# A change to a kernel

A Trainium2 kernel in raw Bass. Each change is traced through the code before it is run; then its result is given, and at the end why.

## The inputs

From the reference program:

~~~python
D_MODEL = 1024
BATCH = 1
SEQ = 256
DEPTH = 1
DEC_BATCH = 8
DEC_SEQ = 1
PAST_LEN = 1024
PAGE_SIZE = 128
N_HEADS_A = 8
HEAD_DIM_A = 64
MOBA_BLOCK = 256
MOBA_TOPK = 3
N_HEADS_B = 4
HEAD_DIM_B = 64
V_DIM_B = 2 * HEAD_DIM_B
WIDTH_A = N_HEADS_A * HEAD_DIM_A
WIDTH_B = N_HEADS_B * 2 * HEAD_DIM_B
D_IN = 3 * WIDTH_A + 3 * WIDTH_B + 2 * D_MODEL
D_FF = 2816
N_MOD = 9
Q_BLOCK = 128
RMS_EPS = 1e-6
kernel_name = "hybrid_moba_diffattn_macaron_step"
~~~

The reference program's inputs, by name, type and shape:

~~~text
x_prompt: float32 [1, 256, 1024]
x_sample: float32 [8, 1, 1024]
cache_k_moba: float32 [1, 80, 128, 8, 64]
cache_v_moba: float32 [1, 80, 128, 8, 64]
cache_k_diff: float32 [1, 80, 128, 4, 128]
cache_v_diff: float32 [1, 80, 128, 4, 128]
page_table: int32 [8, 8]
c_prompt: float32 [1, 1024]
c_sample: float32 [8, 1024]
w_ada: float32 [1, 1024, 9216]
b_ada: float32 [1, 9216]
norm_ffn1: float32 [1, 1024]
ffn1_w_gate: float32 [1, 1024, 2816]
ffn1_w_up: float32 [1, 1024, 2816]
ffn1_w_down: float32 [1, 2816, 1024]
norm_mix: float32 [1, 1024]
w_in: float32 [1, 1024, 5120]
qn_moba: float32 [1, 64]
kn_moba: float32 [1, 64]
qn_diff: float32 [1, 64]
kn_diff: float32 [1, 64]
lambda_q1: float32 [1, 64]
lambda_k1: float32 [1, 64]
lambda_q2: float32 [1, 64]
lambda_k2: float32 [1, 64]
subln_diff: float32 [1, 128]
w_branch_moba: float32 [1, 512, 1024]
w_branch_diff: float32 [1, 512, 1024]
w_out: float32 [1, 1024, 1024]
norm_ffn2: float32 [1, 1024]
ffn2_w_gate: float32 [1, 1024, 2816]
ffn2_w_up: float32 [1, 1024, 2816]
ffn2_w_down: float32 [1, 2816, 1024]
~~~

## The kernel

This version passes the check below. Parts that the changes do not touch are left out, as marked.

~~~python
from contextlib import ExitStack
import numpy as np
import concourse.bass as bass
from concourse import mybir
F32 = mybir.dt.float32
F32R = mybir.dt.float32r
I32 = mybir.dt.int32
ALU = mybir.AluOpType
ACT = mybir.ActivationFunctionType
AX = mybir.AxisListType
P = 128
D = 1024
KC = D // P
TP = 256
TS = 8
T = TP + TS
FF = 2816
FC = FF // P
NPAIR = FC // 2
# ... lines 20 to 22 left out
NPG = PAST // PAGE
NPHYS = 80
EPS = 1e-6
LAM_INIT = 0.2
# ... lines 27 to 33 stand in the diff
W_QKV, W_GATE, W_BR, W_OUT = 34, 46, 54, 58
W_FF2, W_DN2 = 62, 84
ADA_PRO = 4
def stream_plan():
    plan = []
    ada = lambda c: [("ada", c, 0), ("ada", c, 1)]
    for c in range(ADA_PRO):
# ... lines 41 to 57 stand in the diff
    for name, w in (("ident", 128), ("blockdiag", 128), ("ones", 128), ("half", 2), ("sel9", 9), ("sel8", 8), ("perm", 128),
                    ("negslope", 1), ("pageslope", 8), ("coef1", 1), ("coeflam", 1), ("rowA", 1), ("tri", 16),
                    ("dist", 384), ("distrow", 128), ("maskA", 512), ("maskB", 512)):
        CW[name] = (at, w)
        at += w
    return at
# ... lines 64 to 66 left out
def constants():
# ... lines 68 to 71 left out
    put("ident", np.eye(P))
    put("blockdiag", p[:, None] // 64 == p[None] // 64)
    put("ones", 1.0)
    put("half", np.stack([p < 64, p >= 64], 1))
# ... lines 76 to 89 left out
    d0 = np.where(k[None, :128] <= p[:, None], p[:, None] - k[None, :128], BIG)
    d1 = np.where(k[None] <= p[:, None] + 128, p[:, None] + 128 - k[None], BIG)
# ... lines 92 to 99 left out
class Chain:
    def __init__(self, eng, sem):
        self.eng, self.sem, self.base, self.n = eng, sem, 0, 0
    def link(self, ins):
        ins.then_inc(self.sem, 1)
        self.n += 1
        self.eng.wait_ge(self.sem, self.base + self.n)
    def enter(self, i, first, per):
        self.base, self.n, self.per = self.n + (i - first) * per, 0, per
        self.at = self.base
    def leave(self, before, count):
        assert self.n == self.per
        self.base, self.n = 0, before + count * self.per
def build(nc, A, O):
    ctx = ExitStack()
    with ctx:
        at = [((nc.sbuf_base + 31) // 32) * 32]
        end = nc.sbuf_usable_end
        def place(name, shape, dt=F32, where=None):
            size = int(np.prod(shape[1:])) * 4
            where = where if where is not None else at
            h = nc.alloc_sbuf_tensor_at(name, shape, dt, offset=where[0])
            where[0] = (where[0] + size + 31) // 32 * 32
            assert where[0] <= end, (name, where[0], end)
            return h
# ... lines 125 to 140 stand in the diff
        tmps = place("tmps", [P, 2, TS])
        region = at[0]
        r = [region]
        ahi = place("ahi", [P, FC, T], F32R, r)
        alo = place("alo", [P, FC, T], F32R, r)
        sil = place("sil", [P, 2, T], where=r)
        act = place("act", [P, 2, T], where=r)
        yst = place("yst", [P, 2, D], where=r)
        ysts = place("ysts", [TS, D], where=r)
        r = [region]
        xtok = place("xtok", [P, 2, D], where=r)
        xtoks = place("xtoks", [TS, D], where=r)
# ... lines 153 to 159 stand in the diff
        vtoks = place("vtoks", [TS, D], where=r)
        gT = place("gT", [P, 2 * KC, T], where=r)
        stat = place("stat", [P, 64], where=r)
        sall_at = r[0]
        sall = place("sall", [P, NPG, RW], where=r)
        area = r[0]
        qpad = [place(f"qpad{s}", [P, KC, 64], where=[sall_at + s * KC * 64 * 4]) for s in range(2)]
        r = [area]
        vT = place("vT", [P, 2, T], where=r)
        kst = place("kst", [P, 2, 256], where=r)
        ksts = place("ksts", [TS, 256], where=r)
        sqb = place("sqb", [P, 2, T], where=r)
        r = [area]
        kTs = [[place(f"kTs{a}{s}", [P, 512], where=r) for s in range(2)] for a in "AB"]
        r = [area]
        prob = place("prob", [P, PAST], where=r)
        b0 = place("b0", [P, P], where=r)
        ecur = place("ecur", [P, P], where=r)
        dcur = place("dcur", [TS, RW], where=r)
        plog = [place(f"plog{h}", [P, 384], where=r) for h in range(2)]
        pts_at = r[0]
        r = [area]
        om = place("om", [P, 2, 512], where=r)
        r = [pts_at]
        pts = [place(f"pts{h}", [P, 384], where=r) for h in range(2)]
        ncur = place("ncur", [P, 1], where=r)
        ev0 = place("ev0", [P, P], where=r)
        r = [area]
        osq = place("osq", [P, 4, T], where=r)
        bank = ctx.enter_context(nc.psum_tensor("bank", [P, 8, 512], F32))
        def C(name, lo=0, hi=None):
            a, w = CW[name]
            return const[:, a + lo:a + (w if hi is None else hi)]
        ident = C("ident")
        s_raw = [sem(f"raw_landed{s}") for s in range(SLOTS)]
        s_rows, s_crow, s_x, s_const = sem("rows_landed"), sem("crow_landed"), sem("x_landed"), sem("const_landed")
        s_hi, s_lo, s_gemm = sem("hi_ready"), sem("lo_ready"), sem("gemm_done")
# ... lines 197 to 208 left out
        s_turn, s_tok, s_rowout = sem("kv_turned"), sem("kv_tokens_ready"), sem("kv_rows_stored")
        s_qpad, s_kTp = sem("q_padded"), [sem(f"k_turned{a}") for a in "AB"]
        s_kv = [[sem(f"kv_landed{a}{s}") for s in range(KVS)] for a in "AB"]
        s_kTs, s_kS = [sem(f"k_turned_ready{a}") for a in "AB"], [sem(f"k_scored{a}") for a in "AB"]
        s_ncur = sem("own_scores_ready")
        s_sig, s_sigend = sem("gate_out"), sem("last_gates_ready")
        s_ecur, s_cur = sem("current_products"), sem("current_scores")
# ... lines 216 to 218 left out
        s_pv, s_pvd, s_om, s_ext = sem("v_used"), sem("sample_out"), sem("sample_masked"), sem("sample_extracted")
# ... lines 220 to 232 left out
        def ff_block(w, i):
            return km(w)[:, :, bass.ds(i * 256, 256)]
        def fixed_block(n):
            for first, w in ((W_DN1, down_w[0]), (W_DN2, down_w[1])):
                if first <= n < first + 12:
                    cb, third = divmod(n - first, 3)
                    k1 = min(FC, 8 * third + 8)
                    return km(w)[:, 8 * third:k1, cb * 256:cb * 256 + 256], k1 - 8 * third, 256
            if W_QKV <= n < W_BR:
                c = (n - W_QKV) * 256
                return km(A["w_in"])[:, :, c:c + 256], KC, 256
            if W_BR <= n < W_OUT:
                w = A["w_branch_diff"] if n >= W_BR + 2 else A["w_branch_moba"]
                c = (n - W_BR) % 2 * 512
                return km(w)[:, :, c:c + 512], 4, 512
            c = (n - W_OUT) * 256
            return km(A["w_out"])[:, :, c:c + 256], KC, 256
        def half_view(tensor, key, t):
            n = key[1]
            nk, w = (KC, 256) if W_FF1 <= n < W_DN1 or W_FF2 <= n < W_DN2 else fixed_block(n)[1:]
            return tensor[:, 0:nk * w].rearrange("p (k n) -> p k n", k=nk)[:, :, t * w // 2:(t + 1) * w // 2]
        def half_done(n, t):
# ... lines 255 to 270 stand in the diff
                eng.wait_ge(s_pv, 2 * (prev - 16) + ab + 1)
            load_half(eng, ab, (CACHE_K if use < 16 else CACHE_V)[ab], s, half, use)
        def chunk_of(ab, g):
            return (g + 2 * ab) % 4
        def turned_chunk(eng, ab, s, g, copy):
            eng.wait_ge(s_kTp[ab], NPG * s + g + 1)
            if NPG * s + g >= 2:
                eng.wait_ge(s_kS[ab], NPG * s + g - 1)
            copy(kTs[ab][g % 2][:, :], bank[:, 2 + 2 * (g % 2) + ab, :]).then_inc(s_kTs[ab], 1)
        def gate(eng, s, func):
            eng.wait_ge(s_gemm, half_done(W_GATE + s, 1))
            b = 2 if s == 7 else 0
            nc.scalar.activation(gT[:, 2 * s:2 * s + 2, :], bank[:, b:b + 2, 0:T], func).then_inc(s_sig, 1)
# ... lines 284 to 292 stand in the diff
                    sp.wait_ge(s_lo, half_done(prev[1], 1) + 2 * shift)
            def load_ada(c, half, key, shift=0):
                slot_free(key, shift)
                src = A["w_ada"][0].rearrange("(k p) n -> p k n", p=P)[:, 4 * half:4 * half + 4, bass.ds(c * 512, 512)]
                s = slot_of(key)
                sp.dma_start(raw[s][:, :].rearrange("p (k n) -> p k n", k=4), src).then_inc(s_raw[s], 16)
            def load_w(n):
                src, nk, w = fixed_block(n)
                slot_free(("w", n))
                s = slot_of(("w", n))
                sp.dma_start(raw[s][:, 0:nk * w].rearrange("p (k n) -> p k n", k=nk), src).then_inc(s_raw[s], 16)
            def load_ff(w, i, key, shift=0):
                slot_free(key, shift)
                s = slot_of(key)
                sp.dma_start(raw[s][:, :].rearrange("p (k n) -> p k n", k=KC), ff_block(w, i)).then_inc(s_raw[s], 16)
            for c in range(ADA_PRO):
                for half in range(2):
                    load_ada(c, half, ("ada", c, half))
            def ff1_step(i, first, rate):
                d = i - first if rate else 0
                load_ff(gate_w[0], i, ("w", W_FF1 + 2 * first), 2 * d)
                load_ada(ADA_PRO + i, 0, ("ada", ADA_PRO + first, 0), d)
                load_ada(ADA_PRO + i, 1, ("ada", ADA_PRO + first, 1), d)
                load_ff(up_w[0], i, ("w", W_FF1 + 2 * first + 1), 2 * d)
# ... lines 317 to 339 stand in the diff
                kv_load(sp, 0, 2 * s + KVS + 1)
            for n in range(W_BR + 3, W_BR + 6):
                load_w(n)
            for use in range(2 * TS + KVS, 4 * TS):
                kv_load(sp, 0, use)
            for n in range(W_BR + 6, W_FF2):
                load_w(n)
            def ff2_pair(i, key_pair, d):
                load_ff(gate_w[1], i, ("w", W_FF2 + 2 * key_pair), 2 * d)
                load_ff(up_w[1], i, ("w", W_FF2 + 2 * key_pair + 1), 2 * d)
            ff2_pair(0, 0, 0)
            ff2_pair(1, 1, 0)
            with sp.Fori(1, NPAIR // 2) as i:
                ff2_pair(2 * i, 2, 2 * (i - 1))
                ff2_pair(2 * i + 1, 3, 2 * (i - 1))
            ff2_pair(NPAIR - 1, NPAIR - 1, 0)
            for u in range(12):
                load_w(W_DN2 + u)
            for cb in range(4):
                sp.wait_ge(s_ys, 2 * (cb + 1))
                sp.dma_start(O["y_prompt"][0].rearrange("(a p) d -> p a d", p=P)[:, :, cb * 256:cb * 256 + 256],
                             yst[:, :, cb * 256:cb * 256 + 256]).then_inc(s_yout, 16)
                sp.dma_start(O["y_sample"][:, 0, cb * 256:cb * 256 + 256], ysts[:, cb * 256:cb * 256 + 256]).then_inc(s_yout, 16)
            sp.wait_ge(s_yout, 16 * 8)
            sp.wait_ge(s_rowout, 16 * 16)
        @block.gpsimd
# ... lines 366 to 372 stand in the diff
                ab, kind, p = u // 6, u % 6 // 2, u % 2
                if kind == 0:
                    continue
                turned += 1
                pool.wait_ge(s_tok, 2 * turned)
                c0 = 256 * p
                name = ("k", "v")[kind - 1] + ("_moba", "_diff")[ab]
                dst = O[name + "_prompt"][0, 0].rearrange("(a p) h d -> p a (h d)", p=P)[:, :, c0:c0 + 256]
                dsts = O[name + "_sample"][0, :, 0].rearrange("s h d -> s (h d)")[:, c0:c0 + 256]
                f0 = 512 * ab + c0
                src = kst[:, :, :] if kind == 1 else vtok[:, :, f0:f0 + 256]
# ... lines 384 to 390 stand in the diff
            a.dma_start(rows[:, :], A["params"]).then_inc(s_rows, 16)
            a.dma_start(crow[:, :], A["c_rows"]).then_inc(s_crow, 16)
            a.dma_start(xtok[:, :, :], A["x_prompt"][0].rearrange("(a p) d -> p a d", p=P)).then_inc(s_x, 16)
            a.dma_start(xtoks[:, :], A["x_sample"][:, 0, :]).then_inc(s_x, 16)
            def hi(n, t, key=None, d=0):
                key = key or ("w", n)
                s = slot_of(key)
                a.wait_ge(s_raw[s], landed(key) + 16 * d)
                if not (isinstance(n, int) and n < 2):
                    recut = isinstance(n, int) and n in (W_BR, W_BR + 1, W_OUT, W_OUT + 1)
                    a.wait_ge(s_gemm, half_done(n, 1 if recut else t) - 4)
                nc.scalar.activation(half_view(whi[key[1] % 2], key, t), half_view(raw[s], key, t), ACT.Copy).then_inc(s_hi, 1)
            def ada_row(c):
                a.wait_ge(s_ada, c + 1)
                if not (isinstance(c, int) and c == 0):
                    a.wait_ge(s_sel, c)
                nc.scalar.activation(adarow[:, :], bank[:, 4, :], ACT.Copy).then_inc(s_adarow, 1)
            def squares(cb, ready, count):
                a.wait_ge(ready, count)
                nc.scalar.activation(work[:, 2 * cb:2 * cb + 2, :], x[:, 2 * cb:2 * cb + 2, :], ACT.Square).then_inc(s_sq, 1)
            def root(ap, ready, count, done):
                a.wait_ge(ready, count)
# ... lines 413 to 418 left out
            def silu(i, base, pairs):
                a.wait_ge(s_gemm, half_done(base + 2 * i, 1))
# ... lines 421 to 423 left out
            def act_hi(i, pairs):
                a.wait_ge(s_act, pairs + i + 1)
                nc.scalar.activation(ahi[:, bass.ds(2 * i, 2), :], act[:, :, :], ACT.Copy).then_inc(s_ahi, 1)
            def ff_turn(i, base, pairs, key_i, d, ada):
# ... lines 428 to 430 left out
                if ada:
                    ada_row(ADA_PRO + i)
# ... lines 433 to 443 left out
            for c in range(ADA_PRO):
                ada_row(c)
# ... lines 446 to 452 left out
            with a.Fori(1, NPAIR - 1) as i:
                ff_turn(i, W_FF1, 0, 1, i - 1, True)
            ff_turn(NPAIR - 1, W_FF1, 0, NPAIR - 1, 0, True)
            def y_out(cb):
                a.wait_ge(s_yT, cb + 1)
                nc.scalar.activation(yst[:, :, cb * 256:cb * 256 + 256], bank[:, 4, :].rearrange("p (a n) -> p a n", a=2), ACT.Copy).then_inc(s_ys, 1)
# ... lines 459 to 466 stand in the diff
                        squares((m - 11) // 6, s_xup, (m - 11) // 6 + 1)
                    hi(first + m // 2, m % 2)
# ... lines 469 to 475 stand in the diff
                n = W_QKV + u
                ab, kind, p = u // 6, u % 6 // 2, u % 2
                hi(n + 1, 1)
# ... lines 479 to 486 stand in the diff
                src = bank[:, b:b + 2, 0:T]
                if kind < 2:
                    dst = (qT, kT)[kind]
# ... lines 490 to 498 left out
                if kind > 0:
                    toks += 1
            for s in range(TS):
# ... lines 502 to 508 left out
                if s < 6:
                    hi(W_GATE + s + 1, 1)
                    hi(W_GATE + s + 2, 0)
                if s == 6:
                    hi(W_GATE + 7, 1)
            hi(W_BR, 0)
            hi(W_BR, 1)
            gate(a, 6, ACT.Copy)
            hi(W_BR + 1, 0)
            hi(W_BR + 1, 1)
# ... lines 519 to 530 left out
            nc.scalar.activation(sall[:, :, 0:P], bank[:, 6:8, :].rearrange("p a (g r) -> p (a g) r", g=4), ACT.Copy).then_inc(s_pTs, 1)
            a.wait_ge(s_dps, 1)
            nc.scalar.activation(dcur[:, 0:P], bank[0:TS, 3, 0:P], ACT.Copy).then_inc(s_dcur, 1)
# ... lines 534 to 554 left out
            for m in range(4, 10):
                hi(W_BR + m // 2, m % 2)
            a.wait_ge(s_mix, 1)
            nc.scalar.activation(ahi[:, 0:4, :], gT[:, 0:4, :], ACT.Copy).then_inc(s_ahi, 1)
            hi(W_OUT + 1, 0)
            hi(W_OUT + 1, 1)
            a.wait_ge(s_mix, 2)
            nc.scalar.activation(ahi[:, 4:8, :], gT[:, 4:8, :], ACT.Copy).then_inc(s_ahi, 1)
            for m in range(4, 11):
                if m in (6, 8, 10):
                    squares((m - 6) // 2, s_xup, 5 + (m - 6) // 2)
                hi(W_OUT + m // 2, m % 2)
# ... lines 567 to 570 left out
            with a.Fori(0, NPAIR // 2) as i:
                ff_turn(2 * i, W_FF2, NPAIR, 0, i, False)
                ff_turn(2 * i + 1, W_FF2, NPAIR, 1, i, False)
            ff_turn(NPAIR - 1, W_FF2, NPAIR, NPAIR - 1, 0, False)
            down(W_DN2, False)
# ... lines 576 to 578 left out
        def _(v):
            ch = Chain(v, s_vch)
            dve = nc.vector
            def lo(n, t, key=None, d=0):
                key = key or ("w", n)
                s = slot_of(key)
                v.wait_ge(s_raw[s], landed(key) + 16 * d)
                v.wait_ge(s_hi, half_done(n, t))
                dve.tensor_tensor(half_view(wlo[key[1] % 2], key, t), half_view(raw[s], key, t), half_view(whi[key[1] % 2], key, t).bitcast(F32),
                                  ALU.subtract).then_inc(s_lo, 1)
            def mod_add(c):
                v.wait_ge(s_sel, c + 1)
                b = par[:, bass.ds(R_BADA + 4 * c, 4)].unsqueeze(2).broadcast_to([P, 4, 9])
                dve.tensor_tensor(mod[:, bass.ds(4 * c, 4), :], bank[:, 5, 0:36].rearrange("p (t m) -> p t m", t=4), b, ALU.add).then_inc(s_mod, 1)
# ... lines 593 to 600 left out
            def norm_rows(t):
# ... lines 602 to 604 left out
                ch.link(dve.tensor_tensor(ws, x[:, :, TP:T], rstd[:, 0:1, TP:T].broadcast_to([P, KC, TS]), ALU.mult))
# ... lines 606 to 620 left out
            def act_mul(i, base, pairs):
                v.wait_ge(s_sil, pairs + i + 1)
                v.wait_ge(s_gemm, half_done(base + 2 * i + 1, 1))
                dve.tensor_tensor(act[:, :, :], sil[:, :, :], bank[:, 2:4, 0:T], ALU.mult).then_inc(s_act, 1)
            def act_lo(i, ahis):
                v.wait_ge(s_ahi, ahis + i + 1)
                dve.tensor_tensor(alo[:, bass.ds(2 * i, 2), :], act[:, :, :], ahi[:, bass.ds(2 * i, 2), :].bitcast(F32), ALU.subtract).then_inc(s_alo, 1)
            def ff_turn(i, base, pairs, ahis, key_i, d, ada):
# ... lines 629 to 635 left out
                if ada:
                    mod_add(ADA_PRO + i)
# ... lines 638 to 656 left out
            dve.tensor_scalar(misc[:, 2:4], C("half"), misc[:, 0:1], None, ALU.mult).then_inc(s_par, 1)
# ... lines 658 to 670 left out
            for c in range(ADA_PRO):
                mod_add(c)
            v.wait_ge(s_mod, ADA_PRO)
# ... lines 674 to 679 left out
            with v.Fori(1, NPAIR - 1) as i:
                ff_turn(i, W_FF1, 0, 0, 1, i - 1, True)
            ff_turn(NPAIR - 1, W_FF1, 0, 0, NPAIR - 1, 0, True)
            def down(first, gate, ada):
                for m in range(3, 27 if ada else 24):
                    if ada and m == 4:
                        v.wait_ge(s_mod, 6)
                        ch.link(dve.tensor_scalar(mod[:, 2 * KC:3 * KC, :], mod[:, 2 * KC:3 * KC, :], 0.5, None, ALU.mult))
                        v.wait_ge(s_mod, 10)
                        coefficients(1, R_N2)
                    if m in (10, 16, 22):
# ... lines 691 to 705 stand in the diff
                if nk > 1:
                    v.wait_ge(s_qk, nk - 1)
                ch.link(dve.tensor_scalar(rstd[:, :, :], bank[:, 6:8, 0:T], 1.0 / 64, EPS, ALU.mult, ALU.add))
                dve.reciprocal(rstd[:, :, :], rstd[:, :, :]).then_inc(s_nvar, 1)
            def head_norm(u):
                ab, kind, p = u // 6, u % 6 // 2, u % 2
                v.wait_ge(s_nrstd, nk)
                dst = (qT, kT)[kind][:, 4 * ab + 2 * p:4 * ab + 2 * p + 2, :]
                g = 8 + 2 * kind + ab
                dve.scalar_tensor_tensor(out=dst, in0=dst, scalar=misc[:, g:g + 1], in1=rstd[:, :, :], op0=ALU.mult, op1=ALU.mult).then_inc(s_qk, 1)
            def tokens(u):
                ab, kind, p = u // 6, u % 6 // 2, u % 2
                v.wait_ge(s_turn, tk)
                f0 = 512 * ab + 256 * p
                if kind == 1 and tk > 1:
                    v.wait_ge(s_rowout, 32 * (tk - 1))
                dst = kst[:, :, :] if kind == 1 else vtok[:, :, f0:f0 + 256]
                dsts = ksts[:, :] if kind == 1 else vtoks[:, f0:f0 + 256]
                dve.tensor_copy(dst, bank[:, 4, :].rearrange("p (a n) -> p a n", a=2)).then_inc(s_tok, 1)
                dve.tensor_copy(dsts, bank[0:TS, 5, 0:256]).then_inc(s_tok, 1)
            for u in range(13):
                if u < 12:
                    lo(W_QKV + u + 1, 1)
                w = (u - 1) % 6 // 2
# ... lines 730 to 747 stand in the diff
            ch.link(ins)
            def pad_q(s):
                if s >= 2:
                    for ab in range(2):
                        v.wait_ge(s_kS[ab], NPG * (s - 1))
                for h in range(2):
                    ins = dve.tensor_scalar(qpad[s % 2][:, :, 30 + h], qT[:, :, TP + s], C("half", h, h + 1), None, ALU.mult)
# ... lines 755 to 760 left out
            for ab in range(2):
                for h in range(2):
                    ins = dve.tensor_scalar(ev0[:, :].rearrange("p (m s a h) -> p m s a h", m=4, s=TS, a=2)[:, :, :, ab, h], prod[:, 4 * ab:4 * ab + 4, :],
                                            C("half", h, h + 1), None, ALU.mult)
            ins.then_inc(s_ecur, 1)
            v.wait_ge(s_mod, ADAC)
# ... lines 767 to 771 left out
            for s in range(TS):
                for g in range(NPG):
                    turned_chunk(v, 1, s, g, dve.tensor_copy)
                    if g == 2 and 1 <= s < TS - 1:
                        pad_q(s + 1)
                if s < 6:
                    lo(W_GATE + s + 1, 1)
                    lo(W_GATE + s + 2, 0)
                if s == 6:
                    lo(W_GATE + 7, 1)
            for ab in range(2):
                v.wait_ge(s_kS[ab], NPG * TS)
# ... lines 784 to 806 left out
            lo(W_BR, 0)
            lo(W_BR, 1)
# ... lines 809 to 816 left out
            dve.memset(sall[:, :, P:RW], 0.0).then_inc(s_diag, 1)
            lo(W_BR + 1, 0)
            lo(W_BR + 1, 1)
# ... lines 820 to 831 left out
            for c in range(KC):
                for h in range(2):
# ... lines 834 to 840 left out
                    for seg, (e0, e1) in enumerate(((0, 128), (128, 384))):
# ... lines 842 to 855 left out
            v.wait_ge(s_ext, TS)
# ... lines 857 to 868 left out
            for q in range(4):
                ab, half = q // 2, q % 2
# ... lines 871 to 873 left out
                v.wait_ge(s_gemm, half_done(W_BR + q, 1))
                if q == 0:
                    v.wait_ge(s_sig, TS)
# ... lines 877 to 886 left out
            for half in range(2):
                v.wait_ge(s_ahi, NPAIR + half + 1)
                v.wait_ge(s_mix, half + 1)
                dve.tensor_tensor(alo[:, 4 * half:4 * half + 4, :], gT[:, 4 * half:4 * half + 4, :], ahi[:, 4 * half:4 * half + 4, :].bitcast(F32),
                                  ALU.subtract).then_inc(s_alo, 1)
            for m in range(2, 11):
                if m in (6, 8, 10):
                    cb = (m - 6) // 2
                    v.wait_ge(s_gemm, half_done(W_OUT + cb, 1))
                    x_update(2 * (cb % 2), 2 * cb, 5)
                lo(W_OUT + m // 2, m % 2)
            v.wait_ge(s_gemm, half_done(W_OUT + 3, 1))
# ... lines 899 to 901 left out
            with v.Fori(0, NPAIR // 2) as i:
                ff_turn(2 * i, W_FF2, NPAIR, NPAIR + 2, 0, i, False)
                ff_turn(2 * i + 1, W_FF2, NPAIR, NPAIR + 2, 1, i, False)
            ff_turn(NPAIR - 1, W_FF2, NPAIR, NPAIR + 2, NPAIR - 1, 0, False)
            down(W_DN2, 8, False)
        @block.tensor
        def _(pe):
            mm = nc.tensor.matmul
            def product(b, slot, k, w, col, xh, xl, start, stop):
# ... lines 911 to 913 left out
                mm(out, wh, xh, start=start, stop=False)
                mm(out, wh, xl, start=False, stop=False)
                return mm(out, wl, xh, start=False, stop=stop)
            def block_half(b, n, parity, half, xh, xl, nk=KC, w=256, k0=0, first=True, last=True, chunks=None):
                pe.wait_ge(s_lo, half_done(n, half))
                per = w // P // 2
                for t in range(half * per, half * per + per):
                    for k in range(nk):
                        if chunks and t == 0:
                            pe.wait_ge(chunks[0], chunks[1](k))
                        ins = product(b + t, parity, k, w, t * P, xh[:, k0 + k, :], xl[:, k0 + k, :], first and k == 0, last and k == nk - 1)
                ins.then_inc(s_gemm, 1)
            def ada(c, key_c=None, d=0):
                key_c = c if key_c is None else key_c
                if not (isinstance(c, int) and c == 0):
                    pe.wait_ge(s_adarow, c)
                for half in range(2):
                    key = ("ada", key_c, half)
                    s = slot_of(key)
                    pe.wait_ge(s_raw[s], landed(key) + 16 * d)
                    for j in range(4):
                        ins = mm(bank[32 * j:32 * j + 32, 4, :], csilu[:, 4 * half + j, :], raw[s][:, 512 * j:512 * j + 512], start=(half == 0), stop=(half == 1))
                ins.then_inc(s_ada, 1)
            def ada_turn(c):
                pe.wait_ge(s_adarow, c + 1)
                if not (isinstance(c, int) and c == 0):
                    pe.wait_ge(s_mod, c)
                for t in range(4):
                    ins = mm(bank[:, 5, 9 * t:9 * t + 9], adarow[:, P * t:P * t + P], C("sel9"), start=True, stop=True)
                ins.then_inc(s_sel, 1)
            def norm_sum(t, cb):
                pe.wait_ge(s_sq, 4 * t + cb + 1)
                for c in (2 * cb, 2 * cb + 1):
                    ins = mm(bank[:, 6, 0:T], C("ones"), work[:, c, :], start=(c == 0), stop=(c == KC - 1))
# ... lines 948 to 952 left out
            nc.tensor.transpose(bank[:, 7, 0:NROWS], rows[:, :], ident[0:NROWS, 0:NROWS])
            nc.tensor.transpose(bank[:, 6, 0:72], crow[:, :], ident[0:72, 0:72]).then_inc(s_parT, 1)
            pe.wait_ge(s_x, 32)
            for r2 in range(2):
                if r2:
                    pe.wait_ge(s_xfirst, 1)
                for q in range(4):
                    c = 4 * r2 + q
                    for tt in range(2):
                        nc.tensor.transpose(bank[:, q, P * tt:P * tt + P], xtok[:, tt, P * c:P * c + P], ident)
                    ins = nc.tensor.transpose(bank[:, q, TP:T], xtoks[:, P * c:P * c + P], ident[0:TS, 0:TS])
# ... lines 964 to 966 left out
            mm(bank[:, 6, 0:2], C("ones"), misc[:, 2:4], start=True, stop=True).then_inc(s_lamsum, 1)
            pe.wait_ge(s_lamexp, 1)
            ada(0)
            for cb in range(4):
                norm_sum(0, cb)
            ada_turn(0)
            for c in range(1, ADA_PRO):
                ada(c)
                ada_turn(c)
# ... lines 976 to 985 left out
            def ff1_turn(i, key_i, d, chunks=None):
                ff_gate(i, W_FF1 + 2 * i, 0, chunks)
                ada(ADA_PRO + i, ADA_PRO + key_i, d)
                ff_up(i, W_FF1 + 2 * i + 1, 0)
                ada_turn(ADA_PRO + i)
            ff1_turn(0, 0, 0, (s_hlo, lambda k: k + 1))
            with pe.Fori(1, NPAIR) as i:
                ff1_turn(i, 1, i - 1)
            def down(first, pairs, alos, xups, with_ada):
                for cb in range(4):
                    for third in range(3):
                        n = first + 3 * cb + third
                        if cb == 0:
                            pe.wait_ge(s_alo, alos - NPAIR + (4, 8, 11)[third])
                        if third == 0:
# ... lines 1001 to 1003 left out
                                pe.wait_ge(s_act, pairs)
                            else:
                                pe.wait_ge(s_xup, xups + cb - 1)
# ... lines 1007 to 1024 stand in the diff
                pe.wait_ge(s_xup, 8 + cb + 1)
                if cb:
                    pe.wait_ge(s_ys, 2 * cb)
                for t in range(2):
                    for tt in range(2):
                        nc.tensor.transpose(bank[:, 4, 256 * tt + P * t:256 * tt + P * t + P], x[:, 2 * cb + t, P * tt:P * tt + P], ident)
                    ins = nc.tensor.transpose(bank[0:TS, 5, P * t:P * t + P], x[:, 2 * cb + t, TP:T], ident)
                ins.then_inc(s_yT, 1)
            down(W_DN1, NPAIR, NPAIR, 0, True)
            nk = tk = 0
            for u in range(13):
                n = W_QKV + u
# ... lines 1037 to 1043 left out
                kind = w % 6 // 2
                if u > 0 and kind < 2:
# ... lines 1046 to 1048 left out
                    for t in range(2):
                        ins = mm(bank[:, 6 + t, 0:T], C("blockdiag"), sqb[:, t, :], start=True, stop=True)
# ... lines 1051 to 1054 left out
                if u > 0 and kind > 0:
                    ab, p = w // 6, w % 2
                    if kind == 1:
                        pe.wait_ge(s_qk, nk)
                    else:
# ... lines 1060 to 1066 stand in the diff
                        for tt in range(2):
                            nc.tensor.transpose(bank[:, 4, 256 * tt + P * t:256 * tt + P * t + P], src[:, P * tt:P * tt + P], ident)
# ... lines 1069 to 1079 stand in the diff
                for ab in range(2):
                    use = 2 * s + g // 4
                    m = chunk_of(ab, g)
                    if g % 4 == 0:
                        pe.wait_ge(s_kv[ab][use % KVS], kv_landed(use))
                    if NPG * s + g >= 2:
# ... lines 1086 to 1092 stand in the diff
                for ab in range(2):
                    m = chunk_of(ab, g)
                    at_ = 30 - (4 * s + 2 * ab)
                    pe.wait_ge(s_kTs[ab], NPG * s + g + 1)
                    mm(bank[32 * m:32 * m + 32, 6 + g // 4, :], qpad[s % 2][:, 4 * ab + m, at_:at_ + 32], kTs[ab][g % 2][:, :],
                       start=(s == 0 and g % 4 < 2), stop=(s == TS - 1 and g % 4 >= 2)).then_inc(s_kS[ab], 1)
            def gate_block(s):
# ... lines 1100 to 1103 left out
                for t in range(2):
                    block_half(2 if s == 7 else 0, W_GATE + s, (W_GATE + s) % 2, t, hhi, hlo)
            pe.wait_ge(s_proj, 12)
            pe.wait_ge(s_tok, 16)
# ... lines 1108 to 1111 left out
            for s in range(TS):
                for g in range(0, NPG, 2):
                    for ahead in (g + 2, g + 3):
                        if ahead < NPG:
                            chunk_turn(s, ahead)
                        elif s + 1 < TS:
# ... lines 1118 to 1124 left out
            def prompt_scores(c):
                for h in range(2):
                    r0, r1 = 64 * h, 64 * h + 64
                    mm(bank[:, h, 0:128], qT[r0:r1, c, 0:128], kT[r0:r1, c, 0:128], start=True, stop=True)
                    mm(bank[:, h, 128:384], qT[r0:r1, c, 128:256], kT[r0:r1, c, 0:256], start=True, stop=True).then_inc(s_psc, 1)
# ... lines 1130 to 1132 left out
            for g in range(NPG):
                ins = mm(bank[:, 6 + g // 4, P * (g % 4):P * (g % 4) + P], prob[:, P * g:P * g + P], C("perm"), start=True, stop=True)
            ins.then_inc(s_pT, 1)
            pe.wait_ge(s_diag, 2)
            pe.wait_ge(s_sig, TS)
            mm(bank[0:TS, 3, 0:P], C("sel8"), ecur[:, :], start=True, stop=True).then_inc(s_dps, 1)
# ... lines 1139 to 1141 left out
            for c in range(KC):
                if c:
                    pe.wait_ge(s_om, c)
                for half in range(2):
                    for ab in range(2):
                        use = 16 + 2 * c + half
# ... lines 1148 to 1154 stand in the diff
                    r0 = 16 * c + 8 * ab
                    ins = mm(bank[0:32, 4 + ab, :], dcur[:, r0:r0 + 32], vtoks[:, 512 * ab:512 * ab + 512], start=False, stop=True)
                ins.then_inc(s_pvd, 1)
                for h in range(2 if c < 4 else 1):
# ... lines 1159 to 1161 left out
                    for e in range(3):
                        ins = nc.tensor.transpose(bank[:, 6 + h, P * e:P * e + P], plog[h][:, P * e:P * e + P], ident)
# ... lines 1164 to 1169 left out
                for f in range(KC):
                    ins = mm(bank[:, 3, TS * f + c:TS * f + c + 1], om[:, f // 4, P * (f % 4):P * (f % 4) + P], C("ones", 0, 1), start=True, stop=True)
# ... lines 1172 to 1175 left out
                for h in range(2 if c < 4 else 1):
# ... lines 1177 to 1179 left out
                    mm(out[:, 0:TP], vtok[:, 0, v0:v0 + wd], pts[h][:, 0:256], start=True, stop=False)
                    ins = mm(out[:, 128:TP], vtok[:, 1, v0:v0 + wd], pts[h][:, 256:384], start=False, stop=True)
                ins.then_inc(s_po, 1)
            pe.wait_ge(s_osq, 1)
            for q in range(4):
                ins = mm(bank[:, 4 + q, 0:T], C("ones"), osq[:, q, :], start=True, stop=True)
            ins.then_inc(s_osum, 1)
            for q in range(4):
                n = W_BR + q
                ab, half = q // 2, q % 2
# ... lines 1190 to 1194 left out
                for t in range(2):
                    block_half(4 * half, n, n % 2, t, hhi, hlo, nk=4, w=512, k0=4 * ab)
            for cb in range(4):
                n = W_OUT + cb
# ... lines 1199 to 1202 left out
                for t in range(2):
                    block_half(2 * (cb % 2), n, n % 2, t, ahi, alo, chunks=(s_alo, lambda k: NPAIR + 1 + k // 4) if cb == 0 else None)
# ... lines 1205 to 1208 left out
            ff_gate(0, W_FF2, NPAIR, (s_hlo, lambda k: 2 * KC + k + 1))
            ff_up(0, W_FF2 + 1, NPAIR)
            with pe.Fori(0, NPAIR // 2) as i:
                for q in range(1, 3):
                    j = 2 * i + q
                    ff_gate(j, W_FF2 + 2 * j, NPAIR)
                    ff_up(j, W_FF2 + 2 * j + 1, NPAIR)
            down(W_DN2, 2 * NPAIR, 2 * NPAIR + 2, 8, False)
OUTS = [("y_prompt", (1, TP, D)), ("y_sample", (TS, 1, D)),
        ("k_moba_prompt", (1, 1, TP, 8, 64)), ("v_moba_prompt", (1, 1, TP, 8, 64)),
        ("k_diff_prompt", (1, 1, TP, 4, 128)), ("v_diff_prompt", (1, 1, TP, 4, 128)),
        ("k_moba_sample", (1, TS, 1, 8, 64)), ("v_moba_sample", (1, TS, 1, 8, 64)),
        ("k_diff_sample", (1, TS, 1, 4, 128)), ("v_diff_sample", (1, TS, 1, 4, 128))]
# ... lines 1222 to 1224 left out
def kernel(**inputs):
# ... lines 1226 to 1237 left out
    A = {k: nc.dram_tensor(f"in_{k}", a.shape, mybir.dt.from_np(a.dtype), kind="ExternalInput").ap() for k, a in arrays.items()}
    O = {k: nc.dram_tensor(f"out_{k}", s, F32, kind="ExternalOutput").ap() for k, s in OUTS}
    build(nc, A, O)
    r = run_bass_kernel_spmd(nc, [{f"in_{k}": a for k, a in arrays.items()}], core_ids=[0])
    return tuple(r.results[0][f"out_{k}"] for k, _ in OUTS)
~~~

## The check

Each version is built for the chip and then run in the instruction-level simulator with its race detector on. The run must end, and the outputs must be finite and agree with the reference within bounds. A version can fail by a data race, a semaphore race, a deadlock, NaN or inf, wrong values, a read of memory that it has not written, or a refusal by the build. The simulator fills memory that was never written with NaN and refuses most reads of bytes that still belong to an earlier tile. The race detector takes semaphore waits and drains, with what follows from them, as order. Queue order serves between TensorE's matmuls and transposes, except in the row-tile case below; on another engine it does not order a compute instruction's write after an earlier compute instruction's read, whatever the distance. It also counts as data races, when nothing orders them, two engines on one PSUM bank and 32-partition quadrant, reads included; two matmuls from different row tiles of one tiling mode into one bank and quadrant; and two Pool instructions in which different Q7 cores both read or both write the same 16 partitions, the cores being counted from each operand's start partition. A wait on an engine's compute instruction covers its earlier compute instructions. Most reads of SBUF or PSUM bytes last written under another tensor's name are refused, padding included.

## Change 1, to the kernel above

~~~diff
--- before.py
+++ after.py
@@ -27,7 +27,7 @@
 UNIT = 2048
 SLOTS = 4
 ADAC = NMOD * D // 512
-KVS = 2
+KVS = 3
 RW = 152
 BIG = 1e30
 W_FF1, W_DN1 = 0, 22
@@ -41,17 +41,30 @@
         plan += ada(c)
     for i in range(NPAIR):
         plan += [("w", W_FF1 + 2 * i)] + ada(ADA_PRO + i) + [("w", W_FF1 + 2 * i + 1)]
-    for i in range(2):
-        plan += [("w", W_DN1 + 6 * i + u) for u in range(6)] + ada(ADA_PRO + NPAIR + i)
-    plan += [("w", W_QKV + u) for u in range(6)] + ada(ADAC - 1)
-    plan += [("w", n) for n in range(W_QKV + 6, W_DN2 + 12)]
+    for i in range(3):
+        plan += [("w", W_DN1 + 4 * i + u) for u in range(4)] + ada(ADA_PRO + NPAIR + i)
+    plan += [("w", n) for n in range(W_QKV, W_DN2 + 12)]
     return plan
 PLAN = stream_plan()
-POS = {key: i for i, key in enumerate(PLAN)}
+def slots():
+    where, fills, before = {}, {}, {}
+    last = [None] * SLOTS
+    age, count = list(range(-SLOTS, 0)), [0] * SLOTS
+    for i, key in enumerate(PLAN):
+        lent = key[0] == "w" and W_GATE <= key[1] < W_OUT
+        s = min(range(SLOTS - 1 if lent else SLOTS), key=lambda j: age[j])
+        age[s] = i
+        count[s] += 1
+        where[key], fills[key], before[key] = s, count[s], last[s]
+        last[s] = key
+    return where, fills, before
+WHERE, FILLS, BEFORE = slots()
+LENT = SLOTS - 1
+LENT_LAST = max(n for kind, n, *_ in PLAN if kind == "w" and n < W_GATE and WHERE[(kind, n)] == LENT)
 def slot_of(key):
-    return POS[key] % SLOTS
+    return WHERE[key]
 def landed(key):
-    return 16 * (POS[key] // SLOTS + 1)
+    return 16 * FILLS[key]
 CW = {}
 def _columns():
     at = 0
@@ -125,16 +138,19 @@
         def sem(name):
             return ctx.enter_context(nc.semaphore(name))
         const = place("const", [P, NCONST])
+        raw_at = [at[0] + 4 * UNIT * s for s in range(SLOTS)]
         raw = [place(f"raw{s}", [P, UNIT]) for s in range(SLOTS)]
         whi = [place(f"whi{s}", [P, UNIT], F32R) for s in range(2)]
         wlo = [place(f"wlo{s}", [P, UNIT], F32R) for s in range(2)]
         x = place("x", [P, KC, T])
+        hhi_at = at[0]
         hhi = place("hhi", [P, KC, T], F32R)
         hlo = place("hlo", [P, KC, T], F32R)
         mod = place("mod", [P, NMOD * KC, 9])
         par = place("par", [P, NROWS])
         adarow = place("adarow", [P, 512])
         csilu = place("csilu", [P, KC, 32])
+        work_at = at[0]
         work = place("work", [P, KC, T])
         rstd = place("rstd", [P, 2, T])
         misc = place("misc", [P, 64])
@@ -153,7 +169,9 @@
         rows = place("rows", [NROWS, P], where=r)
         crow = place("crow", [72, P], where=r)
         r = [region]
-        kv = [[place(f"kv{a}{s}", [P, 4, 512], where=r) for s in range(KVS)] for a in "AB"]
+        kv = [[place(f"kv{a}{s}", [P, 4, 512], where=r) for s in range(KVS - 1)] for a in "AB"]
+        kv_lent = [place("kvA_lent", [P, 4, 512], where=[raw_at[LENT]]), place("kvB_lentK", [P, 4, 512], where=[work_at]),
+                   place("kvB_lentV", [P, 4, 512], where=[hhi_at])]
         qT = place("qT", [P, KC, T], where=r)
         kT = place("kT", [P, KC, T], where=r)
         vtok = place("vtok", [P, 2, D], where=r)
@@ -255,16 +273,27 @@
             return 2 * n + t + 1
         CACHE_K = (A["cache_k_moba"][0].rearrange("n t h d -> n t (h d)"), A["cache_k_diff"][0].rearrange("n t h d -> n t (h d)"))
         CACHE_V = (A["cache_v_moba"][0].rearrange("n t h d -> n t (h d)"), A["cache_v_diff"][0].rearrange("n t h d -> n t (h d)"))
+        def kv_slot(ab, use):
+            if use % KVS < KVS - 1:
+                return kv[ab][use % KVS]
+            return kv_lent[0 if ab == 0 else 1 if use < 16 else 2]
         def load_half(eng, ab, cache, s, half, use):
             for q in range(4):
                 g = 4 * half + q
                 page = eng.value_load(A["page_table"][s:s + 1, g:g + 1], min_val=0, max_val=NPHYS - 1)
-                eng.dma_start(kv[ab][use % KVS][:, q, :], cache[bass.ds(page, 1)].rearrange("a t d -> (a t) d")).then_inc(s_kv[ab][use % KVS], 16)
+                eng.dma_start(kv_slot(ab, use)[:, q, :], cache[bass.ds(page, 1)].rearrange("a t d -> (a t) d")).then_inc(s_kv[ab][use % KVS], 16)
         def kv_landed(use):
             return 64 * (use // KVS + 1)
         def kv_load(eng, ab, use):
             s, half = divmod(use % 16, 2)
             prev = use - KVS
+            if use == KVS - 1:
+                if ab == 0:
+                    eng.wait_ge(s_lo, half_done(LENT_LAST, 1))
+                else:
+                    eng.wait_ge(s_ecur, 1)
+            if ab == 1 and use >= 16 and use % KVS == KVS - 1 and use - KVS < 16:
+                eng.wait_ge(s_gemm, half_done(W_GATE + 7, 1))
             if 0 <= prev < 16:
                 eng.wait_ge(s_kTs[ab], 4 * prev + 4)
             elif prev >= 16:
@@ -284,9 +313,11 @@
         @block.sync
         def _(sp):
             def slot_free(key, shift=0):
-                if POS[key] < SLOTS:
+                prev = BEFORE[key]
+                if prev is None:
                     return
-                prev = PLAN[POS[key] - SLOTS]
+                if slot_of(key) == LENT and key[0] == "w" and prev[0] == "w" and prev[1] < W_GATE <= key[1]:
+                    sp.wait_ge(s_pv, 2 * (4 * TS - 1 - (4 * TS - 1 - (KVS - 1)) % KVS - 16) + 1)
                 if prev[0] == "ada":
                     sp.wait_ge(s_ada, prev[1] + 1 + shift)
                 else:
@@ -317,23 +348,22 @@
             ff1_step(0, 0, 0)
             with sp.Fori(1, NPAIR) as i:
                 ff1_step(i, 1, 1)
-            for i in range(2):
-                for u in range(6):
-                    load_w(W_DN1 + 6 * i + u)
+            for i in range(3):
+                for u in range(4):
+                    load_w(W_DN1 + 4 * i + u)
                 c = ADA_PRO + NPAIR + i
                 for half in range(2):
                     load_ada(c, half, ("ada", c, half))
             for u in range(6):
                 load_w(W_QKV + u)
-            for half in range(2):
-                load_ada(ADAC - 1, half, ("ada", ADAC - 1, half))
             sp.wait_ge(s_gemm, half_done(W_QKV - 1, 1))
-            for use in range(KVS):
+            for use in range(KVS - 1):
                 kv_load(sp, 0, use)
             for u in range(6, 12):
                 load_w(W_QKV + u)
             for n in range(W_GATE, W_GATE + 3):
                 load_w(n)
+            kv_load(sp, 0, KVS - 1)
             for s in range(TS):
                 load_w(W_GATE + 3 + s)
                 kv_load(sp, 0, 2 * s + KVS)
@@ -366,7 +396,7 @@
         def _(pool):
             pool.dma_start(const[:, :], A["consts"]).then_inc(s_const, 16)
             pool.wait_ge(s_gemm, half_done(W_QKV - 1, 1))
-            for use in range(KVS):
+            for use in range(KVS - 1):
                 kv_load(pool, 1, use)
             turned = 0
             for u in range(12):
@@ -384,7 +414,7 @@
                 srcs = ksts[:, :] if kind == 1 else vtoks[:, f0:f0 + 256]
                 pool.dma_start(dst, src).then_inc(s_rowout, 16)
                 pool.dma_start(dsts, srcs).then_inc(s_rowout, 16)
-            for use in range(KVS, 4 * TS):
+            for use in range(KVS - 1, 4 * TS):
                 kv_load(pool, 1, use)
         @block.scalar
         def _(a):
@@ -459,8 +489,8 @@
                 nc.scalar.activation(ysts[:, cb * 256:cb * 256 + 256], bank[0:TS, 5, 0:256], ACT.Copy).then_inc(s_ys, 1)
             def down(first, ada):
                 for m in range(3, 27 if ada else 24):
-                    if ada and m == 17:
-                        ada_row(ADA_PRO + NPAIR)
+                    if ada and m in (12, 20):
+                        ada_row(ADA_PRO + NPAIR + (m - 12) // 8)
                     if not ada and m in (14, 20):
                         y_out((m - 14) // 6)
                     if ada and m in (11, 17, 23):
@@ -469,7 +499,7 @@
             down(W_DN1, True)
             squares(3, s_xup, 4)
             root(rstd[:, 0, :], s_var, 2, s_rstd)
-            ada_row(ADA_PRO + NPAIR + 1)
+            ada_row(ADAC - 1)
             norm_hi(1)
             nsq = toks = 0
             for u in range(12):
@@ -479,8 +509,6 @@
                 hi(n + 2, 0)
                 if u and (u - 1) % 6 < 4:
                     root(rstd[:, :, :], s_nvar, nsq, s_nrstd)
-                if u == 7:
-                    ada_row(ADAC - 1)
                 b = 2 * (u % 2)
                 c0 = 4 * ab + 2 * p
                 a.wait_ge(s_gemm, half_done(n, 1))
@@ -691,15 +719,15 @@
                         cb = (m - 10) // 6
                         v.wait_ge(s_gemm, half_done(first + 3 * cb + 2, 1))
                         x_update(2 * (cb % 2), 2 * cb, gate)
-                    if ada and m == 20:
-                        mod_add(ADA_PRO + NPAIR)
+                    if ada and m in (15, 23):
+                        mod_add(ADA_PRO + NPAIR + (m - 15) // 8)
                     lo(first + m // 2, m % 2)
                 v.wait_ge(s_gemm, half_done(first + 11, 1))
                 x_update(2, 6, gate)
             down(W_DN1, 2, True)
             variance(1)
             norm_rows(1)
-            mod_add(ADA_PRO + NPAIR + 1)
+            mod_add(ADAC - 1)
             nk = tk = 0
             def head_variance(u):
                 v.wait_ge(s_nsum, nk)
@@ -730,18 +758,13 @@
                 if u > 0 and w < 2:
                     nk += 1
                     head_variance(u - 1)
-                if u == 6:
-                    tk += 1
-                    tokens(u - 1)
                 if u < 12:
                     lo(W_QKV + u + 2, 0)
                 if u > 0 and w < 2:
                     head_norm(u - 1)
-                if u > 0 and w > 0 and u != 6:
+                if u > 0 and w > 0:
                     tk += 1
                     tokens(u - 1)
-                if u == 8:
-                    mod_add(ADAC - 1)
             v.wait_ge(s_qk, 8)
             for buf in range(2):
                 ins = dve.memset(qpad[buf][:, :, :], 0.0)
@@ -1007,18 +1030,19 @@
                         nk = min(FC - 8 * third, 8)
                         for t in range(2):
                             block_half(2 * (cb % 2), n, n % 2, t, ahi, alo, nk=nk, k0=8 * third, first=(third == 0), last=(third == 2))
-                        if with_ada and (cb, third) == (1, 2):
-                            ada(ADA_PRO + NPAIR)
-                        if with_ada and (cb, third) == (2, 1):
-                            ada_turn(ADA_PRO + NPAIR)
+                        u = 3 * cb + third
+                        if with_ada and u in (3, 7):
+                            ada(ADA_PRO + NPAIR + u // 4)
+                        if with_ada and u in (5, 9):
+                            ada_turn(ADA_PRO + NPAIR + u // 8)
                         if with_ada and cb and third == 1:
                             norm_sum(1, cb - 1)
                         if not with_ada and cb and third == 1:
                             y_turn(cb - 1)
                 if with_ada:
-                    ada(ADA_PRO + NPAIR + 1)
+                    ada(ADAC - 1)
                     norm_sum(1, 3)
-                    ada_turn(ADA_PRO + NPAIR + 1)
+                    ada_turn(ADAC - 1)
                 else:
                     y_turn(3)
             def y_turn(cb):
@@ -1060,7 +1084,7 @@
                         pe.wait_ge(s_proj, w + 1)
                     if tk:
                         pe.wait_ge(s_tok, 2 * tk)
-                    if tk == 4:
+                    else:
                         pe.wait_ge(s_mod, ADAC)
                     for t in range(2):
                         src = kT[:, 4 * ab + 2 * p + t, :] if kind == 1 else vT[:, t, :]
@@ -1069,11 +1093,6 @@
                         ins = nc.tensor.transpose(bank[0:TS, 5, P * t:P * t + P], src[:, TP:T], ident)
                     ins.then_inc(s_turn, 1)
                     tk += 1
-                if u == 6:
-                    pe.wait_ge(s_tok, 8)
-                    ada(ADAC - 1)
-                if u == 7:
-                    ada_turn(ADAC - 1)
             pe.wait_ge(s_ecur, 1)
             mm(bank[:, 7, 0:1], ev0[:, :], C("ones", 0, 1), start=True, stop=True).then_inc(s_cur, 1)
             def chunk_turn(s, g):
@@ -1086,7 +1105,7 @@
                         pe.wait_ge(s_kTs[ab], NPG * s + g - 1)
                     b = 2 + 2 * (g % 2) + ab
                     for q in range(4):
-                        ins = nc.tensor.transpose(bank[:, b, P * q:P * q + P], kv[ab][use % KVS][:, q, P * m:P * m + P], ident)
+                        ins = nc.tensor.transpose(bank[:, b, P * q:P * q + P], kv_slot(ab, use)[:, q, P * m:P * m + P], ident)
                     ins.then_inc(s_kTp[ab], 1)
             def chunk_scores(s, g):
                 pe.wait_ge(s_qpad, s + 1)
@@ -1148,7 +1167,7 @@
                         pe.wait_ge(s_kv[ab][use % KVS], kv_landed(use))
                         r0 = 16 * c + 8 * ab
                         for q in range(4):
-                            ins = mm(bank[32 * q:32 * q + 32, 4 + ab, :], sall[:, 4 * half + q, r0:r0 + 32], kv[ab][use % KVS][:, q, :],
+                            ins = mm(bank[32 * q:32 * q + 32, 4 + ab, :], sall[:, 4 * half + q, r0:r0 + 32], kv_slot(ab, use)[:, q, :],
                                      start=(half == 0), stop=(half == 1 and q > 0))
                         ins.then_inc(s_pv, 1)
                 for ab in range(2):
~~~

### Trace

1. The diff in order.
 - `KVS` 2 to 3. Three chunks of 4 gemm blocks plus one ada replace 6+6 in `stream_plan`. `slots()` gives `WHERE`, `FILLS`, `BEFORE`; weights with `W_GATE <= n < W_OUT` use slots 0 to 2 only.
 - Placement: `kvA_lent` over `raw[3]`, `kvB_lentK` over `work`, `kvB_lentV` over `hhi`.
 - `kv_slot`, with extra waits in `kv_load` on `s_lo`, `s_ecur` and `s_gemm`.
 - `slot_free`: an `s_pv` wait when slot 3 returns to weights.
 - sync and gpsimd: two early kv loads, the third later.
 - scalar, vector and tensor: ada 15, 16, 17 moved within `down`; the ada inside the QKV loop removed; `s_mod` wait at `tk` 0.
 - tensor: kv reads go through `kv_slot`.

2. Slot table by hand. `NPAIR` is 11 and `ADAC` is 18. PLAN positions: 0-7 ada prologue, 8-51 FF1, 52-69 down with ada 15, 16, 17, and 70-81 `W_QKV` 34 to 45. The starting ages make this plain round robin, so slot 3 holds positions 71, 75, 79. Position 79 is n = 43, hence `LENT_LAST` = 43. Position 80 goes to slot 0 and 81 to slot 1.
 From position 82 (n = 46) only slots 0 to 2 compete, with ages 80, 81, 78: the order is 2, 0, 1, repeated. n = 57 (position 93) gets slot 1. n = 58 (`W_OUT`, position 94) is not lent; ages are 92, 93, 91, 79, so it gets slot 3 with `BEFORE` = ("w", 43). After that the cycle is 3, 2, 0, 1 with period 4.

3. Do the hardware loops keep their keys right? FF1 has four entries per trip, one per slot. FF2 starts at position 98 in the period-4 cycle, two pairs per trip, one fill per slot per trip. The wait there is `half_done(prev[1], 1) + 2 * shift`, with `shift` = 4(i-1), so 8(i-1), and `s_lo` rises by 8 per trip. The counts match.

4. Can the moved ada work lock up in `down`? PE runs `ada(15)` after u = 3 (n = 25). ACT reaches `ada_row(15)` at m = 12 after `hi` m = 11 (n = 27), whose `s_gemm` wait is `half_done(27,1) - 4`, the end of n = 25. That is met before the ada, and n = 25 needs `lo` only to m = 7. PE runs `ada_turn(15)` after u = 5, needing `lo` m = 11; DVE takes `mod_add(15)` at m = 15, later. For ada 16 PE acts at u = 7 and 9 (`lo` to m = 15 and 19), ACT at m = 20, DVE at m = 23. `u // 4` and `u // 8` give 0 and 1 in both places. ada 17 follows the last block. No cycle there.

5. Bank 4 and bank 5 in QKV: the first token transpose has `tk` 0 and executes `pe.wait_ge(s_mod, ADAC)`. `mod_add(17)` follows `s_sel`, which follows `s_adarow`, so both banks' readers have finished. That line closes the removal of the `tk == 4` wait and of the `u == 6` ada.

6. Loads of ada 15: positions 56, 57, slots 0 and 1, previous n = 22 and 23; `slot_free` waits on their `s_lo`. ada 16 is at 62, 63 with previous n = 26, 27. Both are ahead of the PE's need.

7. Is `raw[3]` free for `kvA_lent` at use 2? `kv_load` waits `s_lo >= half_done(43, 1)` = 88. `lo` itself waited on `s_hi`, so the ACT read of `raw[3]` is covered as well, and every ada tenant is older. Sync has then already issued n = 34 to 48, so nothing DVE needs for n = 43 sits behind it. All 2048 columns are written by four page DMAs before `kv_landed(2)` = 64 lets PE read.

8. `kvB_lentK` over `work` at use 2 waits `s_ecur >= 1`. The marker follows the products from `prod`; where `prod` lies is left out. It serves uses 2, 5, 8, 11, 14. Use 17 goes to `hhi` after `s_gemm >= half_done(W_GATE + 7, 1)`, the last `gate_block` reading `hhi`. `hhi` stays lent through use 29 (c = 6). The line that next writes `hhi` is left out, so no claim is made on it.

9. Semaphore sharing: `s_kv[ab][use % KVS]` has one load of four pages in flight per slot. The next load into it waits for the earlier use to be consumed (`s_kTs >= 4*prev+4` or `s_pv`), which follows the PE wait. The DMA rule in the Trainium skill's page "DMA: Bandwidth & Descriptors", that only a full increment shows landing, is kept, because the waited value is the full 64 per use.

10. Score phase on sync. Trip s: `load_w(49 + s)`, then uses 2s+3 and 2s+4. s = 0: uses 3, 4. s = 3: uses 9, 10. s = 7: n = 56, uses 17, 18. Use 17 waits `s_kTs >= 60` and use 18 waits 64; both are met by the chunk copies, which need uses only up to 15. `load_w(49)` waits on `lo` of 46 from before the loop, and each later one on a `lo` of the trip before. The phase ends normally.

11. Next on sync come `for n in range(W_BR + 3, W_BR + 6): load_w(n)`, that is n = 57, 58, 59, and only then `for use in range(2 * TS + KVS, 4 * TS): kv_load(sp, 0, use)`, uses 19 to 31. n = 57 waits on `lo` of 54 and goes. What does n = 58 wait for? Its slot is 3 = `LENT`, previous 43 < 46 <= 58, so the new line fires: `sp.wait_ge(s_pv, 2 * (31 - (31 - 2) % 3 - 16) + 1)`. (29 % 3) = 2, giving 2 * 13 + 1 = 27.

12. Who raises `s_pv` to 27? Only the V matmuls on tensor, one increment per (use, ab): use 16 gives 1, 2; use 17 gives 3, 4; use 18 gives 5, 6. At c = 1, half 1, use 19, ab 0, PE meets `pe.wait_ge(s_kv[0][19 % 3], kv_landed(19))`, that is slot 1 at 64 * 7 = 448. Uses 1, 4, 7, 10, 13, 16 brought 384. The seventh load is use 19, issued by sync behind the stopped `load_w(58)`. Gpsimd loads `ab` 1 only, so it cannot supply it.

13. Could the wait be met another way? The old scheme had n = 58 wait only for a weight's `s_lo`. Here `s_pv` stops at 6 at most, below 27, while sync holds the load that PE wants. The cycle is sync on `s_pv`, PE on `s_kv[0][1]`, and no schedule avoids it.

14. Remaining places. The tensor reads through `kv_slot` match the writer's choice (`use < 16` on both sides). After return, n = 58 would fill all 2048 columns of `raw3`, so no stale name is read. Region size is unchanged, since `kv` keeps two buffers per side.

15. Weighing. The lent-buffer waits met before the V phase hold on the printed lines; the homes of `prod` and the next `hhi` write are unseen. The circular wait of steps 11 to 13 is certain on every schedule: sync demands 27 V products before loading `W_OUT`, yet the loads for uses 19 and up come after it in its own queue. The forecast is a hang in the V phase.

Verdict before the run: it deadlocks (chance of passing: 3 in 100).

### Result

The version deadlocked.

~~~text
DeadlockException: Deadlock detected!
simulate(): machine quiescent with 40 timeline(s) still parked — deadlock:
  Core 0: SP waits for PE, PE waits for SP.
  The program has branches, so an instruction said to be still to come may never run.
  Core 0: SP is stuck at I-1644 (EventSemaphore, just before kernel.py:334): v_used (Sem173) is 6 and must be >= 27. PE I-10858 (Matmult, kernel.py:1170) would add 1, b
~~~

## Trying a fix

Steps 11 to 13 found it: SP's `v_used` at 6, needing 27, is `s_pv` before `load_w(58)`; the cut PE line is the V matmul at `kernel.py:1170`. Uses 19 to 31 must precede `load_w(58)`; lowering 27 would overwrite `kvA_lent` early.

~~~diff
--- before.py
+++ after.py
@@ -369,9 +369,9 @@
                 kv_load(sp, 0, 2 * s + KVS)
                 kv_load(sp, 0, 2 * s + KVS + 1)
-            for n in range(W_BR + 3, W_BR + 6):
+            for n in range(W_BR + 3, W_BR + 4):
                 load_w(n)
             for use in range(2 * TS + KVS, 4 * TS):
                 kv_load(sp, 0, use)
-            for n in range(W_BR + 6, W_FF2):
+            for n in range(W_BR + 4, W_FF2):
                 load_w(n)
             def ff2_pair(i, key_pair, d):
~~~

Use 31 waits only for `s_pv` 25, so every page load is issued before SP asks for 27, which use 29 supplies. Delaying n = 58 and 59 closes no new cycle: `hi(58)` already waits for the gemm of 56, after the V loop. Slots and fill counts keep their order. The main risk is a hidden race or early write on `hhi`, lent through use 29, whose next writer is left out. Chance of passing: 80 in 100.

The patched version passed the check.

The run confirms the moved loads, though not on a chip. The patch cures the fault and keeps all three lent buffers. It gives up queuing 58 and 59 ahead of the pages. Two statements go too far: "Uses 19 to 31 must precede" holds only to 29, whose `ab` 0 product brings 27; "every page load" covers only the loads of `kv_load(sp, 0, use)`, since gpsimd issues `ab` 1. On lowering 27: in the order that hung, only a threshold of 6 or less lets SP go on; from 3 to 6 the `ab` 0 pages of use 17 have been read, and the harm is that the load of use 20 lands on the unread weights of n = 58 in `raw[3]`.

## Why change 1 failed

The deciding rule comes from the code: one queue must not wait for work that needs a load later in that queue. Before the change n = 58 followed n = 54 in its slot and waited only for that weight's `s_lo`, which needs no V page. The Trainium skill's page "Debugging Trainium Hangs" lists unsatisfiable semaphore waits as a cause of hangs; a chip would hang as well.

The trace in hindsight. The forecast of a hang in the V phase was right, and by the real cause. Steps 11 and 12 decided it: the threshold, the value at which `s_pv` stops and the place of use 19 in the queue all recount.

Step 8 left two doubts on unprinted lines: where `prod` lies and when `hhi` is next written. The failing run stopped in the V phase and does not settle the `hhi` write. The patched version keeps the same lent buffers and passed, so in the simulator both doubts close.

To carry over. When a buffer is lent to a second use and its owner's next load gains a wait for the borrower's last read, list what stands after that load in the same issuing queue, and check that the borrower needs none of it to reach the awaited count.
